# A change to a kernel

A Trainium2 kernel in raw Bass. Each change is traced through the code before it is run; then its result is given, and at the end why.

## The inputs

From the reference program:

~~~python
D_MODEL = 1024
BATCH = 1
SEQ = 1024
DEPTH = 2
DEC_BATCH = 8
DEC_SEQ = 8
PAST_LEN = 8192
PAGE_SIZE = 128
N_BRANCH = 4
D_BRANCH = D_MODEL // N_BRANCH
N_GROUPS = 4
GROUP_DIM = D_BRANCH // N_GROUPS
CONV_A_W = 3
CONV_B_W = 31
POOL_WINDOWS = (2, 4, 8, 16)
POOL_MAX = 16
CHUNK = 128
D_PLE = 256
D_FF = 2816
N_EXPERTS = 8
TOP_K = 2
D_FF_EXPERT = 3584
N_DENSE = (DEPTH + 1) // 2
N_MOE = DEPTH // 2
EPS = 1e-6
OFF_A_H = 0
OFF_A_B = OFF_A_H + D_BRANCH
OFF_A_C = OFF_A_B + D_BRANCH
OFF_CF_A = OFF_A_C + D_BRANCH
OFF_CF_B = OFF_CF_A + D_BRANCH
OFF_POOL = OFF_CF_B + D_BRANCH
OFF_U = OFF_POOL + D_BRANCH
OFF_V = OFF_U + D_BRANCH
OFF_GATE = OFF_V + D_BRANCH
IN_COLS = OFF_GATE + N_BRANCH * D_MODEL
kernel_name = 'gated_conv_pool_sgu_hybrid_step'
~~~

The reference program's inputs, by name, type and shape:

~~~text
x_prompt: float32 [1, 1024, 1024]
x_sample: float32 [8, 8, 1024]
state_conv_a: float32 [2, 8, 2, 256]
state_conv_b: float32 [2, 8, 30, 256]
state_pool: float32 [2, 8, 15, 256]
p_prompt: float32 [2, 1, 1024, 256]
p_sample: float32 [2, 8, 8, 256]
norm_mix_g: float32 [2, 1024]
w_in: float32 [2, 1024, 6144]
conv_a_w: float32 [2, 3, 256]
conv_b_w: float32 [2, 31, 256]
conv_b_bias: float32 [2, 256]
conv_b_ln_g: float32 [2, 256]
conv_b_ln_b: float32 [2, 256]
pool_w: float32 [2, 4, 64, 64]
pool_scale: float32 [2, 256]
sgu_ln_g: float32 [2, 256]
sgu_ln_b: float32 [2, 256]
sgu_w: float32 [2, 4, 128, 128]
sgu_b: float32 [2, 4, 128]
w_branch: float32 [2, 4, 256, 1024]
w_out: float32 [2, 1024, 1024]
norm_ffn_g: float32 [2, 1024]
ffn_w_gate: float32 [1, 1024, 2816]
ffn_w_up: float32 [1, 1024, 2816]
ffn_w_down: float32 [1, 2816, 1024]
router_w: float32 [1, 1024, 8]
moe_w_gate: float32 [1, 8, 1024, 3584]
moe_w_up: float32 [1, 8, 1024, 3584]
moe_w_down: float32 [1, 8, 3584, 1024]
norm_ple_g: float32 [2, 1024]
ple_w_gate: float32 [2, 1024, 1024]
ple_w_proj: float32 [2, 256, 1024]
final_norm_g: float32 [1024]
~~~

## The kernel

This version passes the check below. Parts that the changes do not touch are left out, as marked.

~~~python
from contextlib import ExitStack
import concourse.bass as bass
from concourse import mybir
F32 = mybir.dt.float32
F32R = mybir.dt.float32r
I32 = mybir.dt.int32
U32 = mybir.dt.uint32
ALU = mybir.AluOpType
ACT = mybir.ActivationFunctionType
AXX = mybir.AxisListType.X
P = 128
D = 1024
KC = D // P
# ... lines 14 to 16 left out
NTOK = SEQ + NSEQ * DSEQ
# ... lines 18 to 23 left out
BLOCKS = ((0, 384), (384, 384), (768, 320))
# ... lines 25 to 33 left out
FFN_GROUPS = DFF // 256
MOE_GROUPS = DFE // 256
# ... lines 36 to 39 left out
RAW, HL, BANKS, LOOK = 2, 4, 6, 3
# ... lines 41 to 46 left out
    def next(self):
        self.n += 1
        return self.sem
# ... lines 50 to 52 left out
    def at(self, n, mul=1, div=1):
        v = n // div * mul
        for reg, per in self.terms:
            assert per % div == 0
            v = v + reg * (per // div * mul)
        return v
    def before(self, back, mul=1):
# ... lines 60 to 66 left out
class Engine:
    def __init__(self, eng, own):
        self.eng, self.own, self.last = eng, Count(own), None
    def do(self, ins, sig=None):
        sig = sig or self.own
        ins.then_inc(sig.next(), 1)
        self.last = (sig, sig.n)
        return self.last
    def sync(self, mark=None):
        sig, n = mark or self.last
        self.eng.wait_ge(sig.sem, sig.at(n))
# ... lines 78 to 92 left out
def build(nc, A, O):
# ... lines 94 to 97 left out
    def at(name, shape, dt, off):
        return nc.alloc_sbuf_tensor_at(name, list(shape), dt, offset=off)
# ... lines 100 to 107 left out
    XHI = sb("XHI", [P, KC, NTOK], F32R)
    XLO = sb("XLO", [P, KC, NTOK], F32R)
# ... lines 110 to 126 left out
    PH = place[0]
    END = nc.sbuf_usable_end
    XHF, XLF = XHI[:].bitcast(F32), XLO[:].bitcast(F32)
# ... lines 130 to 178 left out
    XNEW = at("XNEW", [P, KC, NTOK], F32, PH)
    PTOK = at("PTOK", [P, NT, DB], F32, PH + 52224)
# ... lines 181 to 183 left out
    PTILE = [at(f"PTILE{j}", [P, DB], F32, off) for j, off in enumerate(
# ... lines 185 to 251 left out
    ROWT = [at(f"ROWT{i}", [P, D], F32, off) for i, off in enumerate(
# ... lines 253 to 255 left out
    TC = [at(f"TC{i}", [P, KC, P], F32, off) for i, off in enumerate((PH + 33792, PH + 57984))]
# ... lines 257 to 262 left out
    S = {n: sem(n) for n in (
        "raw_ready0", "raw_ready1", "folded", "hi_ready", "lo_ready", "pw_ready0", "pw_ready1", "pw_hi", "pw_lo",
        "mm_done", "evicted", "misc_done", "misc_free", "act_req", "act_done", "split_req", "split_hi", "split_done",
# ... lines 266 to 285 left out
        t0, n = BLOCKS[j]
# ... lines 287 to 308 left out
    W_FFN = 3 * KC + KC + 3 * KC
    W_LAST_DOWN = W_FFN + 6 * FFN_GROUPS
    W_MIX1 = W_FFN + 6 * FFN_GROUPS + 3 * KC + 3 * KC
    MERGE_EARLY = (AR2 - (PH + 34816)) // (NTOK * 4)
    W_MOE = W_MIX1 + 3 * KC + KC + 3 * KC
# ... lines 314 to 432 left out
    def _(g):
# ... lines 434 to 494 left out
        for d in range(KC):
            for j, (t0, n) in enumerate(BLOCKS):
                w = W_LAST_DOWN + 3 * d + j
                g.wait_ge(S["split_hi"], w + 1)
# ... lines 499 to 521 left out
        for c, (r0, n) in enumerate(XBLK):
            g.indirect_dma_start(XG[0:n, c, :], None, XR[0:NTOK, :], bass.IndirectOffsetOnAxis(ap=IDS[0:n, c:c + 1], axis=0)).then_inc(S["xg_ready"], 16)
        g.wait_ge(S["pool_own"], 3)
        for j, (r0, n) in enumerate(XBLK):
# ... lines 526 to 537 left out
        with g.Fori(0, SLOTS) as it:
            with g.If(it < n_items):
# ... lines 540 to 542 left out
                for j, (r0, n) in enumerate(XBLK):
# ... lines 544 to 548 left out
                for j, (r0, n) in enumerate(XBLK):
# ... lines 550 to 565 left out
    def _(pe):
        unit, q, m, pw = Count(), Count(S["mm_done"]), Count(S["misc_done"]), Count()
        split = Count()
# ... lines 569 to 578 left out
        def product(bank, n, slot, hi, lo, splits=None):
            for k in range(KC):
                if splits is not None:
                    pe.wait_ge(S["split_done"], splits(k))
# ... lines 583 to 587 left out
        def blocks_of(HI, LO, splits=None, between=()):
            slot = unit.n % HL
            for j, (t0, n) in enumerate(BLOCKS):
                b = open_bank()
                product(b, n, slot, lambda k: HI[:, k, t0:t0 + n], lambda k: LO[:, k, t0:t0 + n],
                        (lambda k: splits(j, k)) if splits else None).then_inc(q.next(), 1)
                if j < len(between):
                    between[j]()
        def column_unit(HI, LO, splits=None, between=()):
            use()
            blocks_of(HI, LO, splits, between)
            unit.n += 1
        def token_sums(*parts):
            b = misc_bank()
            for j in range(NT):
                n = tokens(j)
                for x, part in enumerate(parts):
                    ins = pe.matmul(PS[0:n, b, j:j + 1], part[:, j * P:j * P + n], ONES[:, 0:1], start=(x == 0), stop=(x == len(parts) - 1))
            ins.then_inc(m.next(), 1)
        def stats():
            pe.wait_ge(S["sq_ready"], sq.take())
            token_sums(SQS)
        def spread():
            pe.wait_ge(S["diag_ready"], diag.take())
            for j, (t0, n) in enumerate(BLOCKS):
# ... lines 613 to 615 left out
        def gate_project(ready, count, Y, splits=None, between=()):
# ... lines 617 to 624 left out
            for d in range(KC):
                use()
                slot = unit.n % HL
                if d == 0:
                    blocks_of(XHI, XLO, splits, between)
# ... lines 630 to 633 left out
                else:
                    for t0, n in BLOCKS:
                        b = open_bank()
                        product(b, n, slot, lambda k: XHI[:, k, t0:t0 + n], lambda k: XLO[:, k, t0:t0 + n]).then_inc(q.next(), 1)
# ... lines 638 to 670 left out
        def down(hi, lo, blocks, after=lambda d: None):
            use(2)
            s0, s1 = unit.n % HL, (unit.n + 1) % HL
            for d in range(KC):
                for t0, n in blocks:
                    b = open_bank()
                    for f, s in enumerate((s0, s1)):
                        pe.matmul(PS[:, b, 0:n], WHI[s][:, d, :], hi[:, f, t0:t0 + n], start=(f == 0), stop=False)
                        pe.matmul(PS[:, b, 0:n], WHI[s][:, d, :], lo[:, f, t0:t0 + n], start=False, stop=False)
                        ins = pe.matmul(PS[:, b, 0:n], WLO[s][:, d, :], hi[:, f, t0:t0 + n], start=False, stop=(f == 1))
                    ins.then_inc(q.next(), 1)
                after(d)
            unit.n += 2
        pe.wait_ge(S["consts"], 3)
        pe.wait_ge(S["nrs_loaded"], 16 * 7)
        b = misc_bank()
        pe.transpose(PS[:, b, 0:7 * KC], NRS[:], IDF[0:7 * KC, 0:7 * KC]).then_inc(m.next(), 1)
        for block, (t0, n) in enumerate(BLOCKS):
            tiles = range(t0 // P, -(-(t0 + n) // P))
            pe.wait_ge(S[f"x_loaded{block}"], 16 * len(tiles))
            for c in range(KC):
                b = open_bank()
                for j in tiles:
                    w = tokens(j)
                    ins = pe.transpose(PS[:, b, j * P - t0:j * P - t0 + w], XIN[0:w, j, c * P:(c + 1) * P], IDF[0:w, 0:w])
                ins.then_inc(q.next(), 1)
            if block == 1:
                pe.wait_ge(S["par_loaded"], 16 * 12)
                b = misc_bank()
                for l in range(DEPTH):
                    for c in range(2):
                        ins = pe.transpose(PS[:, b, (l * 2 + c) * 38:(l * 2 + c) * 38 + 38], PRS[:, l, c * P:(c + 1) * P], IDF[0:38, 0:38])
                ins.then_inc(m.next(), 1)
        for l in range(DEPTH):
            def p_columns(tiles):
                pe.wait_ge(S[f"p_loaded{l}"], 16 * NT)
                for c in range(2):
                    for t0, n in BLOCKS:
                        b = misc_bank()
                        for j in range(t0 // P, -(-(t0 + n) // P)):
                            w = tokens(j)
# ... lines 712 to 719 stand in the diff
                for j, (t0, n) in enumerate(BLOCKS):
                    pe.wait_ge(S["evicted"], KC * (j + 1))
                    b = open_bank()
                    product(b, n, slot, lambda k: XHI[:, k, t0:t0 + n], lambda k: XLO[:, k, t0:t0 + n]).then_inc(q.next(), 1)
                unit.n += 1
                column_unit(XHI, XLO, between=(spread,))
            use(2)
            for j in range(NT):
                n = tokens(j)
                b = misc_bank()
                pair = slice(unit.n % HL, unit.n % HL + 2)
                dst = PS[0:n, b, 0:DB].rearrange("p (h c) -> p h c", h=2)
                for k in range(KC):
                    xh, xl = XHI[:, k, j * P:j * P + n], XLO[:, k, j * P:j * P + n]
                    pe.matmul(dst, xh, WHI_RING[:, pair, k, :], start=(k == 0), stop=False)
                    pe.matmul(dst, xl, WHI_RING[:, pair, k, :], start=False, stop=False)
                    ins = pe.matmul(dst, xh, WLO_RING[:, pair, k, :], start=False, stop=(k == KC - 1))
                ins.then_inc(m.next(), 1)
            unit.n += 2
            pe.wait_ge(S["sgu_loaded"], 16 * (1 + NSEQ + GROUPS + 2) * (l + 1))
            b = misc_bank()
            for q4 in range(GROUPS):
                ins = pe.transpose(PS[:, b, q4 * P:(q4 + 1) * P], SWRAW[:, q4, :], IDF[:])
            ins.then_inc(m.next(), 1)
            b = misc_bank()
            for q4 in range(GROUPS):
                ins = pe.transpose(PS[0:64, b, q4 * 64:(q4 + 1) * 64], BDRAW[:, q4, :], IDF[0:64, 0:64])
            ins.then_inc(m.next(), 1)
            states_in()
            for _ in range(3):
                column_unit(XHI, XLO)
            pe.wait_ge(S["v_ready"], l + 1)
            for c in range(2):
# ... lines 753 to 767 left out
            column_unit(XHI, XLO)
            gate_project("br_d", l + 1, U_SPLIT, between=(lambda: states_out(GLU, YB, PB),))
            for _ in range(4):
                column_unit(XHI, XLO)
            column_unit(XHI, XLO, between=(lambda: states_out(ZA, YA, PA),))
            column_unit(XHI, XLO)
# ... lines 774 to 781 left out
            column_unit(XHI, XLO, between=(channel_sums,))
            pe.wait_ge(S["lnsq_ready"], l + 1)
            token_sums(SQB[:, 0, :], SQB[:, 1, :])
            column_unit(XHI, XLO, between=(spread,))
            gate_project("br_b", l + 1, YB_SPLIT, between=(lambda: states_out(ZP, YP, PC),))
# ... lines 787 to 793 left out
            gate_project("br_c", l + 1, YP_SPLIT, between=(pool_weights,))
            for d in range(KC):
                merged = (W_FFN if l == 0 else W_MOE) - 3 * KC - KC
                column_unit(MHI, MLO, splits=(lambda j, k: merged + k + 1) if d == 0 else None)
            if l == 0:
                hs = Count()
                def step(kind, g, first=False):
                    if kind == "GU":
                        for u in range(4):
                            if first and u == 0:
                                column_unit(XHI, XLO, splits=lambda j, k: W_FFN - 3 * KC + 3 * k + j + 1, between=(stats, spread))
                            else:
                                column_unit(XHI, XLO)
# ... lines 807 to 822 left out
            else:
                further = pe.mark_branch_hint_location()
                assert q.n == Q_MIX1 + 24
                def logits(j):
                    t0, n = BLOCKS[j]
                    b = misc_bank()
                    for k in range(KC):
                        if k in (0, KC - 1):
                            pe.wait_ge(S["split_done"], W_MOE - 3 + (j + 1 if k else 0))
                        hi = lambda **f: pe.matmul(PS[0:2 * NE, b, 0:n], RWS[:, k, :], XHI[:, k, t0:t0 + n], **f)
                        lo_ = lambda: pe.matmul(PS[0:NE, b, 0:n], RWS[:, k, 0:NE], XLO[:, k, t0:t0 + n], start=False, stop=False)
# ... lines 834 to 839 left out
                def rows(j):
# ... lines 841 to 844 left out
                    for h in range(2):
                        b = open_bank()
                        for k in range(4):
                            if summed:
                                ins = pe.transpose(PS[0:n, b, k * P:(k + 1) * P], XF[j][:, 4 * h + k, 0:n], IDF[:])
                            else:
                                for X in (XHI, XLO):
                                    ins = pe.matmul(PS[0:n, b, k * P:(k + 1) * P], X[:, 4 * h + k, j * P:j * P + n], IDR[:], start=(X is XHI), stop=(X is XLO))
# ... lines 853 to 856 left out
                stats()
# ... lines 858 to 893 left out
                def prepare(k):
                    b = misc_bank()
                    for j, (r0, n) in enumerate(XBLK):
# ... lines 897 to 907 left out
                last = MOE_GROUPS - 1
                def gate_up(rows, splits=None):
                    use()
                    b = open_bank()
                    product(b, rows, unit.n % HL, lambda k: XSH[:, k, 0:rows], lambda k: XSL[:, k, 0:rows], splits).then_inc(q.next(), 1)
# ... lines 913 to 916 left out
                def item(rows, begun=0, after=lambda d: None, announce=lambda: None):
# ... lines 918 to 932 left out
                    add_down(rows, last - 3)
                    for u in range(4):
                        gate_up(rows)
                    add_down(rows, last - 2)
# ... lines 937 to 939 left out
                    add_down(rows, last - 1, lambda d: after(d // 2) if d % 2 else None)
                    add_down(rows, last, lambda d: None if d % 2 else after(KC // 2 + d // 2))
# ... lines 942 to 963 left out
                with nc.body("item_begin", valid_engines=[pe.engine]):
# ... lines 965 to 985 left out
                    splits = hs.n
                    hs.n += KC
                    gate_up(CAP, lambda k: hs.at(splits + k + 1))
# ... lines 989 to 1040 left out
                for j in range(NT):
                    n = tokens(j)
                    pe.wait_ge(S[f"gathered{j % GATHERS}"], 32 * (j // GATHERS + 1))
                    for h in range(2):
                        b = open_bank()
                        dst = PS[:, b, 0:4 * P].rearrange("p (k t) -> p k t", k=4)[:, :, 0:n]
                        pe.matmul(dst, IDR[:], XHI[:, 4 * h:4 * h + 4, j * P:j * P + n], start=True, stop=False)
                        pe.matmul(dst, IDR[:], XLO[:, 4 * h:4 * h + 4, j * P:j * P + n], start=False, stop=False)
# ... lines 1049 to 1057 left out
            if l == 0:
                last_down = W_FFN + 6 * FFN_GROUPS
                gate_project("p_ready", 1, P_SPLIT[0], splits=lambda j, k: last_down + 3 * k + j + 1,
                             between=(lambda: (p_columns([PTOK[:, i, :] for i in range(NT)]), stats()), spread))
            else:
                gate_project("p_ready", 2, P_SPLIT[1], splits=lambda j, k: hs.at(hs.n + min(6 * j + 6, 2 * NT)), between=(spread,))
        stats()
        pe.wait_ge(S["xnew_ready"], 3 * KC)
        for j in range(NT):
            n = tokens(j)
            for h in range(2):
                b = misc_bank() if h else open_bank()
                spacer(pe)
                for k in range(4):
                    ins = pe.transpose(PS[0:n, b, k * P:(k + 1) * P], XNEW[:, 4 * h + k, j * P:j * P + n], IDF[:])
                ins.then_inc((m if h else q).next(), 1)
    @block.scalar
    def _(act):
        halves, q, m = Count(S["hi_ready"]), Count(), Count()
        fold, req, split = Count(), Count(S["act_done"]), Count(S["split_hi"])
        scaled = Count(S["act_scaled"])
        kp = [0, kinds]
        def convert(misc=False):
            kind, norm = kp[1][kp[0] // 2]
            here = kp[1] is kinds and kp[0] // 2 in scalar_folds
            kp[0] += 1
            half, tile = halves.n % 2, halves.n // 2
            if norm is not None and here:
                if half == 0:
                    act.wait_ge(S["par_ready"], 1)
                    act.wait_ge(S[f"raw_ready{tile % RAW}"], halves.at(halves.n, 16, 4) + 16)
                    w = WRAW[tile % RAW][:].rearrange("p (k n) -> p k n", k=KC)
                    for k in range(KC):
                        act.activation(w[:, k, :], w[:, k, :], ACT.Copy, scale=gain(norm)[:, k:k + 1]).then_inc(scaled.next(), 1)
                    act.wait_ge(scaled.sem, scaled.at(scaled.n))
            elif norm is not None:
                if half == 0:
                    fold.n += 1
                act.wait_ge(S["folded"], fold.at(fold.n))
            else:
                act.wait_ge(S[f"raw_ready{tile % RAW}"], halves.at(halves.n, 16, 4) + 16)
            if misc:
                act.wait_ge(S["misc_done"], m.at(m.n))
            elif q.n:
                act.wait_ge(S["mm_done"], q.at(q.n))
            act.activation(WHI[halves.n % HL][:], raw_view(tile % RAW, half, kind), ACT.Copy).then_inc(halves.next(), 1)
# ... lines 1104 to 1106 left out
        def split_x(src, dst, n, added=None):
            act.wait_ge(S["split_req"], split.at(split.n + 1))
            act.activation(dst, src, ACT.Copy)
# ... lines 1110 to 1122 left out
        def split_pw():
            act.wait_ge(S[f"pw_ready{pw.n % 2}"], 16 * (pw.n // 2 + 1))
            act.activation(PWH[pw.n % 2][:], PWR[pw.n % 2][:], ACT.Copy).then_inc(S["pw_hi"], 1)
            pw.n += 1
        pw_loads, pw = Count(), Count()
        def split_branch(Y, parts):
            for c in range(2):
                serve(lambda: act.activation(parts[0][:, c, :], Y[:, c, :], ACT.Copy))
# ... lines 1131 to 1133 left out
        def sigmoid_steps(w, following, after=lambda d: None):
            split_pw()
            for u in range(KC):
# ... lines 1137 to 1141 left out
                for j, (t0, n) in enumerate(BLOCKS):
# ... lines 1143 to 1163 left out
        for t0, n in BLOCKS:
            for c in range(KC):
                act.wait_ge(S["mm_done"], q.n + 1)
                act.activation(XHI[:, c, t0:t0 + n], PS[:, q.n % BANKS, 0:n], ACT.Copy).then_inc(split.next(), 1)
# ... lines 1168 to 1172 left out
        for block, (t0, n) in enumerate(BLOCKS):
# ... lines 1174 to 1180 left out
        for l in range(DEPTH):
# ... lines 1182 to 1227 left out
            def merge_high(d):
                act.wait_ge(S["split_req"], split.at(split.n + 1))
                act.activation(MHI[:, d, :], MIXED[:, d, :], ACT.Copy).then_inc(split.next(), 1)
# ... lines 1231 to 1234 left out
            for d in range(KC):
                if not (l == 1 and d >= KC - LOOK):
                    convert()
                for t0, n in BLOCKS:
                    split_x(T[split.n % 2][:, 0:n], XHI[:, d, t0:t0 + n], n)
# ... lines 1240 to 1242 left out
            if l == 0:
                m.n += 3
                def step(kind, g, last=False):
                    if kind == "GU":
# ... lines 1247 to 1251 left out
                        for f in range(2):
                            convert()
                            q.n += 3
                            for t0, n in BLOCKS:
                                act.wait_ge(S["split_req"], split.at(split.n + 1))
                                act.activation(HHI[g % 2][:, f, t0:t0 + n], T[split.n % 2][:, 0:n], ACT.Copy).then_inc(split.next(), 1)
                    else:
                        convert()
                        if last:
                            load_pw(A["ple_w_proj"][0], 0)
                            for d in range(KC):
                                for j, (t0, n) in enumerate(BLOCKS):
                                    split_x(T[split.n % 2][:, 0:n], XHI[:, d, t0:t0 + n], n, added=3 * d + j - 1)
# ... lines 1265 to 1277 left out
                for s in tail:
                    step(*s, last=(s == tail[-1]))
            else:
                act.wait_ge(S["scale_ready"], 1)
                for j in range(NT):
                    n = tokens(j)
                    for h in range(2):
                        act.wait_ge(S["mm_done"], q.n + 1)
                        src = PS[0:n, q.n % BANKS, :]
                        act.activation(ROWT[j][0:n, h * 512:h * 512 + 512], src, ACT.Copy, scale=RTOK[0:n, j:j + 1]).then_inc(S["evicted"], 1)
# ... lines 1288 to 1294 left out
                for _ in range(LOOK):
# ... lines 1296 to 1303 left out
                def prepare(k):
                    act.wait_ge(S["misc_done"], m.at(m.n + 1))
                    act.sem_inc(S["spacer"], 1)
                    act.activation(XSH[:, k, :], PS[:, 6 + m.n % 2, 0:CAP], ACT.Copy, scale=gain(3)[:, k:k + 1]).then_inc(split.next(), 1)
                    m.n += 1
                def item_out(number, row):
                    act.wait_ge(S["ys_out"], number * 48)
                    for j, (r0, n) in enumerate(XBLK):
                        act.wait_ge(S["ys_full"], number * 3 + (j + 1))
                        act.dma_start(YS[bass.ds(row + r0, n), :], YT[j][0:n, :]).then_inc(S["ys_out"], 16)
                def step(kind, g, conv, between=lambda: None):
                    if kind == "GU":
# ... lines 1316 to 1319 left out
                        for f in range(2):
                            conv()
                            q.n += 1
                            act.wait_ge(S["split_req"], split.at(split.n + 1))
                            act.activation(EHI[g % 2][:, f, :], T[split.n % 2][:, 0:CAP], ACT.Copy).then_inc(split.next(), 1)
                    else:
                        conv()
                        between()
# ... lines 1328 to 1330 left out
                first, second, *middle, late, last = list(groups(MOE_GROUPS))
                act.br_lt(extras, 1, on_true="act_firsts", on_false="act_further").branch_hint(further)
                with nc.body("act_further", valid_engines=[act.engine]):
                    with act.Fori(0, SLOTS - NE) as it:
                        with act.If(it < extras):
                            row = act.value_load(ITEMS[0:1, bass.ds(it + L_ROW, 1)], min_val=0, max_val=PAIRS)
                            st = looped(cs, it, per)
                            kp[0] = LOOK
# ... lines 1339 to 1344 left out
                            for s in (*middle, late, last):
# ... lines 1346 to 1349 left out
                act.activation(SCRAP[:], EPSC[:], ACT.Copy, scale=gain(3)[:, 0:1])
                for k in range(KC):
                    prepare(k)
                with act.Fori(0, NE) as e:
# ... lines 1354 to 1356 left out
                    kp[0] = LOOK
# ... lines 1358 to 1368 left out
                    for s in middle:
                        step(*s, conv)
                    step(*late, conv, between=lambda: half(0))
                    step(*last, conv, between=lambda: half(1))
                leave(cs, st, per, NE)
                row = act.value_load(ITEMS[0:1, bass.ds(n_items + L_ROW, 1)], min_val=0, max_val=PAIRS)
                item_out(n_items, row)
                m.n += 6
                kp[0], kp[1] = kp_main + LOOK, kinds
                fold.n += (LOOK + 1) // 2
                load_pw(A["ple_w_proj"][1], 0)
                split_branch(PTS[1], P_SPLIT[1])
                m.n += 6
                for j in range(NT):
                    n = tokens(j)
                    for h in range(2):
                        act.wait_ge(S["mm_done"], q.at(q.n + 1))
                        act.sem_inc(S["spacer"], 1)
                        src = PS[:, q.n % BANKS, 0:4 * P].rearrange("p (k t) -> p k t", k=4)[:, :, 0:n]
                        act.activation(XHI[:, 4 * h:4 * h + 4, j * P:j * P + n], src, ACT.Copy).then_inc(split.next(), 1)
                        if j > 1 and h == 0:
                            act.wait_ge(S["sums_taken"], j - 1)
                        act.activation(TC[j % 2][:, 4 * h:4 * h + 4, 0:n], src, ACT.Square).then_inc(S["squared"], 1)
                        q.n += 1
                m.n += 1
            if l == 0:
                split_branch(PTS[0], P_SPLIT[0])
                m.n += 6 + 1
            norm_sqrt()
            m.n += 3
            split_pw()
            for d in range(KC):
                if d < KC - 1:
# ... lines 1402 to 1408 stand in the diff
                    x = XNEW[:, d, t0:t0 + n]
                    act.activation(T[2 + split.n % 2][:, 0:n], x, ACT.Square).then_inc(split.next(), 1)
                    if l == 1:
                        act.wait_ge(S["split_hi"], split.at(split.n))
                        act.sem_inc(S["spacer"], 1)
                        act.activation(x, x, ACT.Copy, scale=gain(6)[:, d:d + 1]).then_inc(S["xnew_ready"], 1)
                for j, (t0, n) in enumerate(BLOCKS):
                    if j == 2 and d < KC - 1:
                        split_pw()
                    sigmoid(n, d, j)
# ... lines 1419 to 1432 stand in the diff
        for j in range(NT):
            n = tokens(j)
            if j >= OUTS:
                act.wait_ge(S[f"outputs{j % OUTS}"], 16 * (j // OUTS))
            act.wait_ge(S["misc_done"], m.at(m.n + 1))
            act.sem_inc(S["spacer"], 1)
            act.activation(YOUT[j % OUTS][0:n, 512:D], PS[0:n, 6 + m.n % 2, :], ACT.Copy, scale=RTOK[0:n, j:j + 1]).then_inc(S["misc_free"], 1)
            m.n += 1
            act.wait_ge(S["misc_free"], m.at(m.n))
            act.wait_ge(S["y_full"], j + 1)
            dst = O["y_p"][0, j * P:(j + 1) * P, :] if j < NT - 1 else O["y_s"].rearrange("s t d -> (s t) d")
            act.sem_inc(S["spacer"], 1)
            act.dma_start(dst, YOUT[j % OUTS][0:n, :]).then_inc(S[f"outputs{j % OUTS}"], 16)
        for i in range(OUTS):
            act.wait_ge(S[f"outputs{i}"], 16 * len(range(i, NT, OUTS)))
        act.wait_ge(S["stage_out"], 16 * 7 * DEPTH)
        act.wait_ge(S["v_out"], 32 * DEPTH)
    @block.vector
    def _(dve):
        v = Engine(dve, S["dve_own"])
        conv, q, m = Count(S["lo_ready"]), Count(S["evicted"]), Count(S["misc_free"])
        req, split = Count(S["act_req"]), Count(S["split_done"])
        sreq = Count(S["split_req"])
        kp = [0, kinds]
        def convert():
            kind, norm = kp[1][kp[0] // 2]
            kp[0] += 1
            dve.wait_ge(S["hi_ready"], conv.at(conv.n + 1))
            s = conv.n % HL
            v.do(dve.tensor_tensor(WLO[s][:], raw_view(conv.n // 2 % RAW, conv.n % 2, kind), WHI[s][:].bitcast(F32), ALU.subtract), conv)
        def main_ready():
            dve.wait_ge(S["mm_done"], q.at(q.n + 1))
            return PS[:, q.n % BANKS, :]
        def misc_ready():
# ... lines 1467 to 1469 left out
        def finish_x():
            if not pending:
                return
            d, j, src, n_req, low, add = pending.pop()
            t0, n = BLOCKS[j]
            dve.wait_ge(S["split_hi"], sreq.at(n_req))
            if low:
                v.do(dve.tensor_tensor(XLO[:, d, t0:t0 + n], src, XHF[:, d, t0:t0 + n], ALU.subtract), None if add else split)
            if not add:
                v.sync()
                return
            sq = T[2 + (n_req - 1) % 2][:, 0:n]
            if d == 0:
                v.do(dve.tensor_copy(SQS[:, t0:t0 + n], sq), split)
            else:
                v.do(dve.tensor_tensor(SQS[:, t0:t0 + n], SQS[:, t0:t0 + n], sq, ALU.add), split)
            v.sync()
        def split_x(d, j, src, low=True, add=True):
            dve.sem_inc(sreq.next(), 1)
            finish_x()
            pending.append((d, j, src, sreq.n, low, add))
# ... lines 1491 to 1497 left out
        def diagonals():
            for j, (t0, n) in enumerate(BLOCKS):
# ... lines 1500 to 1527 left out
        def split_pw():
            dve.wait_ge(S["pw_hi"], pw.n + 1)
            s = pw.n % 2
            v.do(dve.tensor_tensor(PWL[s][:], PWR[s][:], PWH[s][:].bitcast(F32), ALU.subtract))
# ... lines 1532 to 1534 left out
        def split_branch(Y, parts):
# ... lines 1536 to 1538 left out
            for c in range(2):
                dve.wait_ge(S["act_done"], req.at(req.n - 1 + c))
                v.do(dve.tensor_tensor(parts[1][:, c, :], Y[:, c, :], parts[0][:, c, :].bitcast(F32), ALU.subtract))
# ... lines 1542 to 1546 left out
        def merge_low(d):
            dve.wait_ge(S["split_hi"], split.at(split.n + 1))
            v.do(dve.tensor_tensor(MLO[:, d, :], MIXED[:, d, :], MHI[:, d, :].bitcast(F32), ALU.subtract), split)
# ... lines 1550 to 1558 left out
        def gate_project(br_first, br_pulls, merge=False):
# ... lines 1560 to 1573 left out
            for d in range(KC):
# ... lines 1575 to 1583 left out
                if merge:
                    dve.sem_inc(sreq.next(), 1)
        def padded_unit(buf, pad, c, times=False, tmp=[0]):
            convert()
            for j, (t0, n) in enumerate(BLOCKS):
# ... lines 1589 to 1598 left out
                else:
                    ds = pieces(j, buf[:, c, :], pad)
                    for x, (a, b, dst) in enumerate(ds):
# ... lines 1602 to 1633 left out
            for h in range(2):
                v.do(dve.memset(WIN[64 * h:64 * h + 64, c:c + 1], float(WINDOWS[2 * c + h])))
        v.sync()
        dve.sem_inc(S["sgu_zeroed"], 1)
        v.do(dve.reciprocal(WINV[:], WIN[:]))
        dve.wait_ge(S["consts"], 3)
        v.do(dve.tensor_copy(IDR[:], IDF[:]))
        for c in range(2):
            v.do(dve.tensor_scalar(FIXT[:, c, :], FIXT[:, c, :], WIN[:, c:c + 1], None, ALU.min))
        v.sync()
        v.do(dve.reciprocal(FIXT[:], FIXT[:]))
        v.sync()
        sqc = Count(S["sq_ready"])
        v.do(dve.memset(RTOK[:], 1.0))
        v.sync()
        dve.sem_inc(S["rtok_clear"], 1)
        ps = misc_ready()
        v.do(dve.tensor_copy(PAR[:, 152:152 + 7 * KC], ps[:, 0:7 * KC]), m)
        v.sync()
        dve.sem_inc(S["par_ready"], 1)
        for j, (t0, n) in enumerate(BLOCKS):
            for c in range(KC):
                ps = main_ready()
                dve.wait_ge(S["split_hi"], sreq.n + 1)
                sreq.n += 1
                v.do(dve.tensor_tensor(XLO[:, c, t0:t0 + n], ps[:, 0:n], XHF[:, c, t0:t0 + n], ALU.subtract), q)
            if j == 1:
                ps = misc_ready()
                v.do(dve.tensor_copy(PAR[:, 0:152], ps[:, 0:152]), m)
        v.sync()
        split.n += sreq.n
        dve.sem_inc(S["split_done"], sreq.n)
        dve.sem_inc(S["split_req"], sreq.n)
        convert()
# ... lines 1668 to 1678 stand in the diff
                norm()
            else:
                norm_rows()
                diagonals()
                convert()
                spread_rstd()
            v.do(dve.memset(MV[:], 1.0))
            for c in range(2):
                convert()
                for t0, n in BLOCKS:
                    ps = main_ready()
                    v.do(dve.tensor_tensor(UB[:, c, t0:t0 + n], ps[:, 0:n], RSTD[:, t0:t0 + n], ALU.mult), q)
            convert()
            for j in range(NT):
                n = tokens(j)
                ps = misc_ready()
                v.do(dve.tensor_scalar(V[0:n, j, :], ps[0:n, 0:DB], RTOK[0:n, j:j + 1], None, ALU.mult), m)
                v.sync()
                v.do(dve.bn_stats(BNS[0:n, j, :], V[0:n, j, :]))
                v.sync()
                v.do(dve.bn_aggr(MV[0:n, j, :], BNS[0:n, j, :]))
            ps = misc_ready()
            v.do(dve.tensor_tensor(WT[:], ps.rearrange("p (g t) -> p g t", g=GROUPS), TRIL[:].unsqueeze(1).to_broadcast([P, GROUPS, P]),
                                   ALU.mult), m)
            ps = misc_ready()
            v.do(dve.tensor_tensor(BD[:], ps[0:64, 0:GROUPS * 64].rearrange("p (g t) -> p g t", g=GROUPS),
                                   TRIL[0:64, 0:64].unsqueeze(1).to_broadcast([64, GROUPS, 64]), ALU.mult), m)
            v.do(dve.memset(GLU[:, :, 0:PB], 0.0))
            ps = misc_ready()
            for c in range(2):
                for h in range(2):
                    x = (c * 2 + h) * 120
                    v.do(dve.tensor_copy(pad_sample(GLU, c, PB)[:, 4 * h:4 * h + 4, 0:PB], ps[:, x:x + 120].rearrange("p (s t) -> p s t", s=4)),
# ... lines 1712 to 1720 left out
            for j in range(NT):
                n = tokens(j)
                v.do(dve.tensor_scalar(V[0:n, j, :], V[0:n, j, :], MV[0:n, j, 0:1], VR[0:n, j:j + 1], ALU.subtract, ALU.mult))
# ... lines 1724 to 1760 left out
            def conv_b():
# ... lines 1762 to 1766 left out
                for k in range(PB + 1):
                    for x, (c, src, dst) in enumerate(parts):
# ... lines 1769 to 1838 left out
            def pool_c():
# ... lines 1840 to 1843 left out
                last = [None, None]
                for s in range(1, POOL_MAX):
                    for c in range(2):
# ... lines 1847 to 1850 left out
                        if last[c]:
                            v.sync(last[c])
                        for x, (src, dst) in enumerate(at_(c, s, h)):
                            first = at_(c, 0, h)[x][0] if s == 1 else dst
                            last[c] = v.do(dve.tensor_tensor(dst, first, src, ALU.add))
                            yield
                v.sync()
                for c in range(2):
                    v.do(dve.tensor_tensor(YP[:, c, 0:16], YP[:, c, 0:16], FIXT[:, c, :], ALU.mult))
                    (src, dst), (ssrc, sdst) = at_(c, 0, None)
                    v.do(dve.scalar_tensor_tensor(dst[:, 16:], dst[:, 16:], WINV[:, c:c + 1], src[:, 16:], ALU.mult, ALU.subtract))
                    v.do(dve.scalar_tensor_tensor(sdst, sdst, WINV[:, c:c + 1], ssrc, ALU.mult, ALU.subtract))
                    yield
                v.sync()
                for c in range(2):
                    v.do(dve.tensor_tensor(YP[:, c, 0:16], YP[:, c, 0:16], ZP[:, c, PC:PC + 16], ALU.subtract))
# ... lines 1867 to 1887 left out
            for d in range(KC):
                if not (l == 1 and d >= KC - LOOK):
                    convert()
                if l == 1 and d == 3:
# ... lines 1892 to 1894 left out
                    v.do(dve.tensor_tensor(TRIS[:], TRIL[:], IDF[:], ALU.subtract))
# ... lines 1896 to 1900 left out
                    v.do(dve.tensor_tensor(RWS[:, :, NE:2 * NE], RW[:], RWS[:, :, 0:NE].bitcast(F32), ALU.subtract))
                    v.sync()
                    dve.sem_inc(S["rw_split"], 1)
                for j, (t0, n) in enumerate(BLOCKS):
                    ps = main_ready()
                    t = T[sreq.n % 2][:, 0:n]
                    v.do(dve.tensor_tensor(t, ps[:, 0:n], XHF[:, d, t0:t0 + n], ALU.add), q)
# ... lines 1908 to 1911 left out
            finish_x()
            dve.sem_inc(sqc.next(), 1)
            dve.wait_ge(S["stage_out"], 16 * stage.n)
            if l == 0:
                norm()
                for d in range(KC):
                    v.do(dve.tensor_tensor(ACC[:, d, :], XHF[:, d, :], XLF[:, d, :], ALU.add))
                v.sync()
                def step(kind, g, last=False):
                    if kind == "GU":
# ... lines 1922 to 1928 left out
                        for f in range(2):
                            convert()
                            for j, (t0, n) in enumerate(BLOCKS):
                                ps = main_ready()
                                t = T[sreq.n % 2][:, 0:n]
# ... lines 1934 to 1939 left out
                                dve.sem_inc(sreq.next(), 1)
                                dve.wait_ge(S["split_hi"], sreq.at(sreq.n))
                                v.do(dve.tensor_tensor(HLO[g % 2][:, f, t0:t0 + n], t, HHI[g % 2][:, f, t0:t0 + n].bitcast(F32), ALU.subtract), split)
                                v.sync()
                    else:
                        convert()
                        for d in range(KC):
                            for j, (t0, n) in enumerate(BLOCKS):
                                ps = main_ready()
                                if last:
                                    t = T[sreq.n % 2][:, 0:n]
# ... lines 1951 to 1956 left out
                        finish_x()
# ... lines 1958 to 1962 left out
                cs = [conv, q, req, split, sreq, v.own]
                per = {conv: 12, q: 72, req: 12, split: 12, sreq: 12, v.own: 12}
# ... lines 1965 to 1970 left out
                for s in tail:
                    step(*s, last=(s == tail[-1]))
                dve.wait_ge(S["squares_added"], 3 * KC)
                dve.sem_inc(sqc.next(), 1)
            else:
                formed = Count(S["xf_ready"])
                def row_sums(j):
                    t = slice(j * P, j * P + tokens(j))
                    v.do(dve.tensor_tensor(XF[j][:, :, 0:tokens(j)], XHF[:, :, t], XLF[:, :, t], ALU.add), formed)
                row_sums(0)
                for j, (t0, n) in enumerate(BLOCKS):
# ... lines 1982 to 2006 left out
                for k in range(2):
                    v.do(dve.tensor_tensor(TW[:, k, :], MX[:, :, k], MX[:, :, 1 - k], ALU.subtract))
# ... lines 2009 to 2052 left out
                v.do(dve.tensor_tensor(C0[:], C0[:], KEY[:, 1:2].to_broadcast([P, NT]), ALU.subtract))
# ... lines 2054 to 2080 left out
                v.do(dve.tensor_tensor(more(SIZE), every(cnt), caps, ALU.subtract))
# ... lines 2082 to 2098 left out
                v.do(dve.tensor_tensor(lrow(b), lrow(a), lrow(ACTIVE), ALU.subtract))
# ... lines 2100 to 2122 left out
                cs = [conv, q, m, req, split, sreq]
                per = {conv: 2 * len(item_kinds), q: 12 * MOE_GROUPS, m: 14, req: 2 * MOE_GROUPS, split: KC + 2 * MOE_GROUPS,
                       sreq: KC + 2 * MOE_GROUPS}
                kp_main = kp[0]
                kp[0], kp[1] = 0, item_kinds * 2
                for _ in range(LOOK):
# ... lines 2129 to 2140 left out
                def prepare(k):
                    dve.wait_ge(S["split_hi"], split.at(split.n + 1))
                    spacer(dve)
                    v.do(dve.scalar_tensor_tensor(XSL[:, k, :], PS[:, 6 + m.n % 2, 0:CAP], gain(3)[:, k:k + 1], XSH[:, k, :].bitcast(F32),
                                                  ALU.mult, ALU.subtract), m)
                    v.sync()
                    dve.sem_inc(split.next(), 1)
                    if k == KC - 1:
                        dve.sem_inc(S["split_req"], KC)
                        sreq.n += KC
# ... lines 2151 to 2160 left out
                def step(kind, g, between=lambda d: None):
                    if kind == "GU":
                        for f in range(2):
# ... lines 2164 to 2168 left out
                            between(f)
                        for f in range(2):
                            ps = main_ready()
                            t = T[sreq.n % 2][:, 0:CAP]
# ... lines 2173 to 2176 left out
                            dve.sem_inc(sreq.next(), 1)
                            convert()
                            dve.wait_ge(S["split_hi"], sreq.at(sreq.n))
                            v.do(dve.tensor_tensor(ELO[g % 2][:, f, :], t, EHI[g % 2][:, f, :].bitcast(F32), ALU.subtract), split)
                            v.sync()
                            between(2 + f)
                    else:
                        for d in range(KC):
# ... lines 2185 to 2192 left out
                            between(d)
                        v.sync()
                        convert()
                first, second, *middle, late, last = list(groups(MOE_GROUPS))
                dve.br_lt(extras, 1, on_true="dve_firsts", on_false="dve_further").branch_hint(further)
                with nc.body("dve_further", valid_engines=[dve.engine]):
                    with dve.Fori(0, SLOTS - NE) as it:
                        with dve.If(it < extras):
                            st = looped(cs, it, per)
                            kp[0] = LOOK
# ... lines 2203 to 2205 left out
                            step(*second, between=lambda u: item_out(it, u) if u < len(XBLK) else None)
                            for s in (*middle, late, last):
# ... lines 2208 to 2213 left out
                with dve.Fori(0, NE) as e:
                    place = extras + e
                    st = looped(cs, e, per)
                    kp[0] = LOOK
                    step(*first)
                    step(*second, between=lambda u: item_out(place, u) if u < len(XBLK) else None)
                    for s in middle:
                        step(*s)
                    step(*late, between=lambda d: prepare(d // 2) if d % 2 else None)
                    step(*last, between=lambda d: None if d % 2 else prepare(KC // 2 + d // 2))
                leave(cs, st, per, NE)
                kp[0], kp[1] = kp_main + LOOK, kinds
                for j in range(len(XBLK)):
                    item_out(n_items, j)
                dve.wait_ge(S["act_done"], req.at(req.n))
                for e in range(2):
                    v.do(dve.tensor_tensor(DG[:, e], IDF[:].unsqueeze(1).to_broadcast([P, NT, P]), TW[:, e, :].unsqueeze(2).to_broadcast([P, NT, P]), ALU.mult))
                v.sync()
                dve.sem_inc(S["weights_ready"], 1)
                p_columns(PTS[1], P_SPLIT[1])
                for j in range(NT):
                    n = tokens(j)
                    for h in range(2):
                        dve.wait_ge(S["squared"], 2 * j + h + 1)
                        ps = PS[:, q.n % BANKS, 0:4 * P].rearrange("p (k t) -> p k t", k=4)[:, :, 0:n]
                        x0 = XLO[:, 4 * h:4 * h + 4, j * P:j * P + n]
                        v.do(dve.tensor_tensor(x0, ps, XHF[:, 4 * h:4 * h + 4, j * P:j * P + n], ALU.subtract), q)
                        v.sync()
                        dve.sem_inc(split.next(), 1)
                    dve.sem_inc(S["gather_used"], 1)
                    tc = lambda a, b: TC[j % 2][:, a:b, 0:n]
                    v.do(dve.tensor_tensor(tc(0, 4), tc(0, 4), tc(4, 8), ALU.add))
                    v.sync()
                    v.do(dve.tensor_tensor(tc(0, 2), tc(0, 2), tc(2, 4), ALU.add))
                    v.sync()
                    dve.sem_inc(S["summed"], 1)
                sreq.n += 2 * NT
                dve.sem_inc(S["split_req"], 2 * NT)
            if l == 0:
                p_columns(PTS[0], P_SPLIT[0])
# ... lines 2254 to 2260 stand in the diff
                    ps = main_ready()
                    dve.wait_ge(S["act_done"], req.at(served))
                    v.do(dve.tensor_tensor(t, ps[:, 0:n], t, ALU.mult), q)
                    v.sync()
                    x = XNEW[:, d, t0:t0 + n]
                    v.do(dve.tensor_tensor(x, t, XHF[:, d, t0:t0 + n], ALU.add))
                    v.sync()
                    v.do(dve.tensor_tensor(x, x, XLF[:, d, t0:t0 + n], ALU.add))
                    v.sync()
                    return x
                if d == 0:
                    three = [gates(d, j) for j in range(3)]
                    whole = []
                    for j in range(3):
                        if j == 2:
                            split_pw()
                        whole.append(add_gated(j, *three[j]))
                    for j in range(3):
                        split_x(d, j, whole[j], low=False)
                else:
                    for j in range(3):
                        if j == 2 and d < KC - 1:
                            split_pw()
# ... lines 2284 to 2294 stand in the diff
            n = tokens(j)
            if j >= OUTS:
                dve.wait_ge(S[f"outputs{j % OUTS}"], 16 * (j // OUTS))
            ps = main_ready()
            v.do(dve.tensor_scalar(YOUT[j % OUTS][0:n, 0:512], ps[0:n, :], RTOK[0:n, j:j + 1], None, ALU.mult), q)
            v.sync()
            dve.sem_inc(S["y_full"], 1)
    es.close()
_INS = ["x_prompt", "x_sample", "state_conv_a", "state_conv_b", "state_pool", "p_prompt", "p_sample", "norm_mix_g", "w_in",
        "conv_a_w", "conv_b_w", "conv_b_bias", "conv_b_ln_g", "conv_b_ln_b", "pool_w", "pool_scale", "sgu_ln_g", "sgu_ln_b",
        "sgu_w", "sgu_b", "w_branch", "w_out", "norm_ffn_g", "ffn_w_gate", "ffn_w_up", "ffn_w_down", "router_w", "moe_w_gate",
        "moe_w_up", "moe_w_down", "norm_ple_g", "ple_w_gate", "ple_w_proj", "final_norm_g"]
_OUTS = [("y_p", (1, SEQ, D)), ("y_s", (NSEQ, DSEQ, D)),
         ("a_p", (DEPTH, 1, 2, DB)), ("b_p", (DEPTH, 1, 30, DB)), ("c_p", (DEPTH, 1, 15, DB)), ("v_p", (DEPTH, 1, P, DB)),
         ("a_s", (DEPTH, NSEQ, 2, DB)), ("b_s", (DEPTH, NSEQ, 30, DB)), ("c_s", (DEPTH, NSEQ, 15, DB)), ("v_s", (DEPTH, NSEQ, DSEQ, DB))]
def kernel(**inputs):
    import numpy as _np
    import concourse.bacc as _bacc
    from concourse import mybir as _mybir
    from concourse.bass_utils import run_bass_kernel_spmd as _run
    nc = _bacc.Bacc("TRN2", target_bir_lowering=False, num_devices=1)
    arrays, a, o = {}, {}, {}
    for name in _INS:
        x = _np.ascontiguousarray(inputs[name])
        arrays[f"in_{name}"] = x
        a[name] = nc.dram_tensor(f"in_{name}", x.shape, _mybir.dt.from_np(x.dtype), kind="ExternalInput").ap()
    for name, shape in _OUTS:
        o[name] = nc.dram_tensor(f"out_{name}", shape, _mybir.dt.float32, kind="ExternalOutput").ap()
    build(nc, a, o)
    r = _run(nc, [arrays], core_ids=[0])
    return tuple(r.results[0][f"out_{name}"] for name, _ in _OUTS)
~~~

## The check

Each version is built for the chip and then run in the instruction-level simulator with its race detector on. The run must end, and the outputs must be finite and agree with the reference within bounds. A version can fail by a data race, a semaphore race, a deadlock, NaN or inf, wrong values, a read of memory that it has not written, or a refusal by the build. The simulator fills memory that was never written with NaN and refuses most reads of bytes that still belong to an earlier tile. The race detector takes semaphore waits and drains, with what follows from them, as order. Queue order serves between TensorE's matmuls and transposes, except in the row-tile case below; on another engine it does not order a compute instruction's write after an earlier compute instruction's read, whatever the distance. It also counts as data races, when nothing orders them, two engines on one PSUM bank and 32-partition quadrant, reads included; two matmuls from different row tiles of one tiling mode into one bank and quadrant; and two Pool instructions in which different Q7 cores both read or both write the same 16 partitions, the cores being counted from each operand's start partition. A wait on an engine's compute instruction covers its earlier compute instructions. Most reads of SBUF or PSUM bytes last written under another tensor's name are refused, padding included.

## Change 1, to the kernel above

~~~diff
--- before.py
+++ after.py
@@ -712,8 +712,8 @@
                             ins = pe.transpose(PS[:, b, j * P - t0:j * P - t0 + w], tiles[j][0:w, c * P:(c + 1) * P], IDF[0:w, 0:w])
                         ins.then_inc(m.next(), 1)
             if l:
-                column_unit(XHI, XLO, splits=lambda j, k: W_MIX1 + KC * j + k + 1, between=(stats, spread))
-                column_unit(XHI, XLO)
+                column_unit(XHI, XLO, splits=lambda j, k: W_MIX1 - 3 + (KC + 1) * j + k + 2, between=(lambda: None, stats))
+                column_unit(XHI, XLO, between=(spread,))
             else:
                 use()
                 slot = unit.n % HL
@@ -1402,7 +1402,8 @@
                     load_pw(A["ple_w_proj"][l], d + 1)
                 elif l == 0:
                     load_pw(A["w_branch"][1, BR_D], 0)
-                if not (l == 1 and d >= KC - LOOK):
+                last = l == 0 and d == KC - 1
+                if not (last or (l == 1 and d >= KC - LOOK)):
                     convert()
                 def squares(t0, n):
                     act.wait_ge(S["split_req"], split.at(split.n + 1))
@@ -1419,14 +1420,15 @@
                     q.n += 2
                     if d:
                         squares(t0, n)
+                    if last:
+                        for k in range(KC):
+                            act.wait_ge(S["split_req"], split.at(split.n + 1))
+                            act.activation(XHI[:, k, t0:t0 + n], XNEW[:, k, t0:t0 + n], ACT.Copy).then_inc(split.next(), 1)
                 if d == 0:
                     for t0, n in BLOCKS:
                         squares(t0, n)
             if l == 0:
-                for t0, n in BLOCKS:
-                    for d in range(KC):
-                        act.wait_ge(S["split_req"], split.at(split.n + 1))
-                        act.activation(XHI[:, d, t0:t0 + n], XNEW[:, d, t0:t0 + n], ACT.Copy).then_inc(split.next(), 1)
+                convert()
         norm_sqrt()
         m.n += 1
         act.wait_ge(S["rtok_ready"], 1)
@@ -1668,11 +1670,7 @@
         convert()
         for l in range(DEPTH):
             if l:
-                for j, (t0, n) in enumerate(BLOCKS):
-                    for d in range(KC):
-                        dve.wait_ge(S["split_hi"], sreq.at(sreq.n - 3 * KC + j * KC + d + 1))
-                        v.do(dve.tensor_tensor(XLO[:, d, t0:t0 + n], XNEW[:, d, t0:t0 + n], XHF[:, d, t0:t0 + n], ALU.subtract), split)
-                v.sync()
+                convert()
                 v.do(dve.memset(BDRAW[:], 0.0))
                 v.sync()
                 dve.sem_inc(S["sgu_zeroed"], 1)
@@ -2254,7 +2252,8 @@
             norm()
             split_pw()
             for d in range(KC):
-                if not (l == 1 and d >= KC - LOOK):
+                last = l == 0 and d == KC - 1
+                if not (last or (l == 1 and d >= KC - LOOK)):
                     convert()
                 def add_gated(j, t, served):
                     t0, n = BLOCKS[j]
@@ -2284,11 +2283,20 @@
                         gate = gates(d, j)
                         finish_x()
                         split_x(d, j, add_gated(j, *gate), low=False)
+                        if last:
+                            t0, n = BLOCKS[j]
+                            finish_x()
+                            if j == len(BLOCKS) - 1:
+                                dve.sem_inc(sqc.next(), 1)
+                            dve.sem_inc(S["split_req"], KC)
+                            for k in range(KC):
+                                sreq.n += 1
+                                dve.wait_ge(S["split_hi"], sreq.at(sreq.n))
+                                v.do(dve.tensor_tensor(XLO[:, k, t0:t0 + n], XNEW[:, k, t0:t0 + n], XHF[:, k, t0:t0 + n], ALU.subtract), split)
+                            v.sync()
             finish_x()
-            dve.sem_inc(sqc.next(), 1)
-            if l == 0:
-                sreq.n += 3 * KC
-                dve.sem_inc(S["split_req"], 3 * KC)
+            if l:
+                dve.sem_inc(sqc.next(), 1)
         norm_tokens()
         dve.sem_inc(S["rtok_ready"], 1)
         for j in range(NT):
~~~

### Trace

**Step 1. Hunks.**
- PE, l=1 opening: wait formula of the first column unit. `stats` goes after block 1, `spread` after block 0 of the second unit.
- ACT, gate loop: `last` is true for l=0, d=7, and skips that `convert()`.
- ACT: the 24 copies XNEW to XHI move into d=7, eight per block. The skipped `convert()` comes after the loop.
- DVE, l=1 opening: the 24 XLO subtractions go, one `convert()` comes.
- DVE, gate loop: same `last`, same skip.
- DVE: after each d=7 block come `finish_x()`, `split_req` += 8, eight XLO subtractions and `v.sync()`. `sq_ready` is raised at j=2; for l=1 it stays at the end.

**Step 2. The wait formula.**
`W_MIX1` ends in `+ 3 * KC + 3 * KC`; the old formula `W_MIX1 + KC * j + k + 1` makes it the `split_done` value after all 24 squares. Each gate-loop square adds one `split_done` in `finish_x` (low=False, add=True). Before block (7,0) is finished, 21 are done: W_MIX1-3. Block j then gives one square and eight XLO writes, so (j,k) lands at W_MIX1-3 + 9j + 1 + k + 1.
- (0,0): W_MIX1-1. (1,3): W_MIX1+11. (2,7): W_MIX1-3+18+9 = W_MIX1+24.

The formula `(KC + 1) * j + k + 2` gives the same. The end total W_MIX1+24 is the old one, so `W_MOE`-based waits and `merge_low`'s use of `split.n` as a `split_hi` count keep their values.

**Step 3. Does the square of (6,2) finish before (7,0)?**
At d=7, j=0: `gates`, then `finish_x()` pops (6,2), then `split_x` raises `split_req` and appends (7,0). The new `finish_x()` pops (7,0) at once, waiting `split_hi` for n_req. It is therefore the 22nd square, followed by the eight XLO writes. At j=1 the earlier `finish_x()` finds nothing pending. The order assumed in step 2 holds.

**Step 4. ACT and DVE handshake, can it lock?**
ACT per block: sigmoid, `squares(t0, n)` waiting one `split_req`, then eight copies each waiting `split.n + 1`. DVE per block: `gates`, `add_gated` waiting `act_done`, `split_x` (+1), `finish_x` waiting the square, +8, then eight waits on `split_hi` with `sreq.n += 1` each. With s requests before the block, ACT needs s+1, then s+2..s+9; DVE supplies exactly s+1, then s+9. DVE's first copy wait is s+2, ACT's first copy. After block 0 both counts stand at s+9, and DVE issues `gates(7,1)`, which ACT's next sigmoid needs. No cycle at j=0, 1 or 2.

Square buffers: ACT writes `T[2 + split.n % 2]` and DVE reads `T[2 + (n_req - 1) % 2]`, with split.n = n_req-1. Squares of d=7 are nine requests apart, an odd number, so the parity still alternates. The last reader of the reused half was finished with `v.sync()` before the request. This matches.

**Step 5. Is XHI overwritten under a reader?**
ACT writes XHI[:, 0:8, block j] while the gate phase still runs. Readers of those columns:
- PE's d=7 gate product of block j. DVE's `main_ready()` in `add_gated` waits `mm_done` for block j's projection, and ACT's `q.n += 2` per block puts the gate product no later. The +8 on `split_req` follows on DVE, so ACT is ordered behind those reads.
- DVE's `tensor_tensor(x, t, XHF...)` and the XLF add. Both end in `v.sync()` before the +8.
- PE's gate products of blocks j+1, j+2 read other columns: 0–383, 384–767 and 768–1087 do not overlap.

The same facts order DVE's XLO write, including its write after its own XLF read, which queue order alone would not. XNEW source: all eight k of block j were written at d=0..7, each with `v.sync()`. Both operands are SBUF; the copy and the subtraction are unchanged instructions.

**Step 6. PE enters U0 early: banks.**
PE may now run U0 block 0 while block (7,1) is being gated. U0 takes product numbers Qe, Qe+1, Qe+2 and so on. With six banks, Qe reuses (7,0)'s first bank, Qe+1 its second, Qe+2 (7,1)'s first. Block 0's matmul waits split_done W_MIX1-1, which follows `add_gated` of (7,0), its PSUM read and the ACT sigmoid. Block 1 waits the values after (7,1), block 2 those after (7,2). Each bank reuse is thus covered by the split waits, besides `open_bank`. PE reading XHI block 0 while ACT writes block 1 touches different bytes.

**Step 7. `stats` and `spread`.**
`stats` waits `sq_ready`, raised once for l=0 at j=2, after the last SQS add and its `v.sync()`; for l=1 after the loop by `if l:`. The count of this gate-phase raise stays one per layer. Block 1 of U0 does not depend on it.

`spread` waits `diag_ready`, which DVE makes in `norm()` from `stats`. Before it PE runs U0 block 2 and the second unit's block 0, four banks of six, needing no eviction from layer 1. DVE evicts nothing until `norm()` has passed. The misc order stats, spread is the same, so the `m` counters agree. No cycle.

**Step 8. The deferred `convert()`.**
Normally unit i converts half i+3. Skipping at d=7 (unit U0-1) leaves halves U0 and U0+1 ready, exactly the two column units that PE can reach before DVE's `norm()`. Half U0+2 is converted by ACT after the loop, waiting `mm_done` at Qe, which PE reaches unaided. Its slot (U0+2)%4 belonged to U0-2, finished. DVE's `convert()` at l=1 waits `hi_ready` for that half. One removal and one addition on each engine keep `kp`, `fold` and `halves` in step. ACT needs nothing from DVE in between.

**Step 9. Names and removed waits.**
`last` is rebound in both engine functions. The earlier `last` of the groups is used only in calls before the gate loop, and `step` has its own parameter, so no closure sees the new value. The removed DVE loop's `v.sync()` has its counterpart at j=2, ahead of `memset(BDRAW)`; ACT's XNEW reads are covered there by `split_hi`.

Waits in left-out lines that use an intermediate `split_done` or `split_hi` value between W_MIX1-3 and W_MIX1+24 cannot be checked; the printed users at such values are PE's changed wait and DVE's own waits: on `split_hi`, in `finish_x` and before the new XLO subtractions, and on `split_done`, in the `v.sync()` that follows each of these.

**Step 10. Weighing.**
No fault has appeared in the counts, the handshake, the banks or the weight ring. The riskiest new access is ACT's write of XHI block j during the gate phase; `ps = main_ready()` in `add_gated`, then its `v.sync()` and the +8 on `split_req`, close it. A pass is expected, with the unseen users of mid-range counts as the remaining risk.

Verdict before the run: it passes the check (chance of passing: 87 in 100).

### Result

The version passed the check. It also gave the right result on a Trainium2 chip.

## Why change 1 passed

A near version deadlocked:

~~~text
DeadlockException: Deadlock detected!
simulate(): machine quiescent with 55 timeline(s) still parked — deadlock:
  core 0 I-10017: parked on SemWait { wait: SyncWait { sync_type: semaphore, id: 117, ant_name: Some("split_done"), wait_mode: sem_ge_imm, wait_value: Some(169), wait_reg: None }, receive_overhead_ns: 29 }
  core 0 I-1
~~~

From that version to this one:

~~~diff
--- before.py
+++ after.py
@@ -2284,15 +2284,15 @@
                         finish_x()
                         split_x(d, j, add_gated(j, *gate), low=False)
-                    if last:
-                        t0, n = BLOCKS[j]
-                        finish_x()
-                        if j == len(BLOCKS) - 1:
-                            dve.sem_inc(sqc.next(), 1)
-                        dve.sem_inc(S["split_req"], KC)
-                        for k in range(KC):
-                            sreq.n += 1
-                            dve.wait_ge(S["split_hi"], sreq.at(sreq.n))
-                            v.do(dve.tensor_tensor(XLO[:, k, t0:t0 + n], XNEW[:, k, t0:t0 + n], XHF[:, k, t0:t0 + n], ALU.subtract), split)
-                        v.sync()
+                        if last:
+                            t0, n = BLOCKS[j]
+                            finish_x()
+                            if j == len(BLOCKS) - 1:
+                                dve.sem_inc(sqc.next(), 1)
+                            dve.sem_inc(S["split_req"], KC)
+                            for k in range(KC):
+                                sreq.n += 1
+                                dve.wait_ge(S["split_hi"], sreq.at(sreq.n))
+                                v.do(dve.tensor_tensor(XLO[:, k, t0:t0 + n], XNEW[:, k, t0:t0 + n], XHF[:, k, t0:t0 + n], ALU.subtract), split)
+                            v.sync()
             finish_x()
             if l:
~~~

The riskiest place is the hand-over inside d=7. ACT now runs, per block, a sigmoid, one square and eight XHI copies, each copy waiting `split.at(split.n + 1)` on `split_req`. DVE must therefore release those eight before it needs ACT's next sigmoid. The line that keeps this right is `dve.sem_inc(S["split_req"], KC)` executed inside `for j in range(3)`, after every block.

In the near version the whole `if last:` body stands one level out, so it runs once, after the loop, with j=2. With s requests before block 0, DVE gives s+1; ACT does the square and parks at s+2. DVE goes on to j=1, where `add_gated` waits `act_done` for a sigmoid that ACT has not reached. Neither can move.

The message fits. `FFN_GROUPS` is 2816 // 256 = 11, so `W_FFN` = 56, `W_LAST_DOWN` = 122 and `W_MIX1` = 170. The parked `split_done` value 169 is `W_MIX1 - 3 + 2`, the wait for (j, k) = (0, 0): the first XLO piece. DVE had reached 168 at most. I-10017 is likely PE's; the message names no engine. The rule, a wait whose increment sits behind the waiter, comes from the code and the message.

The trace in hindsight. The forecast was right. Step 4 decided it: s+1, then s+2 to s+9, with the eight released before `gates(7,1)`. The near version's run shows what happens without that release. Step 2's values recount: W_MIX1-1 is 169, W_MIX1+11 is 181, W_MIX1+24 is 194.



Step 6's bank order within d=7 and step 4's remark on `gates` rest on left-out lines. Step 9's doubt about unseen waits on intermediate counts is settled by the pass for the simulator, and the correct chip result agrees.

To carry over. When copies that wait on a request semaphore move into a loop that also exchanges other results between the same two engines, check by indentation that the requests are raised in every trip, before the requester waits for the other engine's next result.
